# A change to a kernel

A Trainium2 kernel in Tile for eight cores. Each change is traced through the code before it is run; then its result is given, and at the end why.

## The inputs

From the reference program:

~~~python
D_MODEL = 2048
BATCH = 1
SEQ = 256
DEPTH = 1
HEAD_DIM = 128
A_Q_HEADS = 8
A_KV_HEADS = 2
A_REP = A_Q_HEADS // A_KV_HEADS
WINDOW = 128
BLOCK = 128
B_HEADS = 4
D_FF = 5632
ROPE_THETA = 10000.0
EPS = 1e-6
NEG_INF = -1e30
A_Q = A_Q_HEADS * HEAD_DIM
A_KV = A_KV_HEADS * HEAD_DIM
A_WIDTH = A_Q
B_QK = B_HEADS * 2 * HEAD_DIM
B_V = B_HEADS * 2 * HEAD_DIM
B_WIDTH = B_V
GATE_W = 2 * D_MODEL
W_IN_COLS = A_Q + 2 * A_KV + 2 * B_QK + B_V + GATE_W
SPLITS = tuple(np.cumsum([A_Q, A_KV, A_KV, B_QK, B_QK, B_V, D_MODEL])[:].tolist())
kernel_name = "hybrid_gated_window_gqa_diff_attn_macaron"
_drawn_inputs = setup_float32
def setup_float32(seed: int = 0) -> dict:
    key = jax.random.key(0)
    ks = jax.random.split(key, 24)
    L = DEPTH
    def nrm(k, shape, fan_in):
        return jax.random.normal(k, shape, jnp.float32) * (fan_in ** -0.5)
    def gain(k, dim):
        return 1.0 + 0.05 * jax.random.normal(k, (L, dim), jnp.float32)
    return {
        "x": jax.random.normal(ks[0], (BATCH, SEQ, D_MODEL), jnp.float32),
        "ffn1_pre_g": gain(ks[1], D_MODEL),
        "ffn1_w_gate": nrm(ks[2], (L, D_MODEL, D_FF), D_MODEL),
        "ffn1_w_up": nrm(ks[3], (L, D_MODEL, D_FF), D_MODEL),
        "ffn1_w_down": nrm(ks[4], (L, D_FF, D_MODEL), D_FF),
        "ffn1_post_g": gain(ks[5], D_MODEL),
        "mix_pre_g": gain(ks[6], D_MODEL),
        "w_in": nrm(ks[7], (L, D_MODEL, W_IN_COLS), D_MODEL),
        "gate_bias": 0.01 * jax.random.normal(ks[8], (L, GATE_W), jnp.float32),
        "sink_logit": 0.5 * jax.random.normal(ks[9], (L, A_Q_HEADS), jnp.float32),
        "lambda_q1": 0.1 * jax.random.normal(ks[10], (L, HEAD_DIM), jnp.float32),
        "lambda_k1": 0.1 * jax.random.normal(ks[11], (L, HEAD_DIM), jnp.float32),
        "lambda_q2": 0.1 * jax.random.normal(ks[12], (L, HEAD_DIM), jnp.float32),
        "lambda_k2": 0.1 * jax.random.normal(ks[13], (L, HEAD_DIM), jnp.float32),
        "subln_g": gain(ks[14], 2 * HEAD_DIM),
        "w_proj_a": nrm(ks[15], (L, A_WIDTH, D_MODEL), A_WIDTH),
        "w_proj_b": nrm(ks[16], (L, B_WIDTH, D_MODEL), B_WIDTH),
        "w_out": nrm(ks[17], (L, D_MODEL, D_MODEL), D_MODEL),
        "mix_post_g": gain(ks[18], D_MODEL),
        "ffn2_pre_g": gain(ks[19], D_MODEL),
        "ffn2_w_gate": nrm(ks[20], (L, D_MODEL, D_FF), D_MODEL),
        "ffn2_w_up": nrm(ks[21], (L, D_MODEL, D_FF), D_MODEL),
        "ffn2_w_down": nrm(ks[22], (L, D_FF, D_MODEL), D_FF),
        "ffn2_post_g": gain(ks[23], D_MODEL),
    }
def setup_float32(seed=0):
    import zlib
    import numpy as np
    out = dict(_drawn_inputs(seed))
    spreads = {}
    factors = {'gate_bias': 8.0, 'sink_logit': 8.0, 'ffn2_post_g': 3.646}
    for name, (base, spread) in spreads.items():
        noise = np.random.default_rng([zlib.crc32(name.encode()), seed]).standard_normal(out[name].shape)
        drawn = base * np.exp(spread * noise) if base else spread * noise
        out[name] = __import__('jax').numpy.asarray(drawn.astype(out[name].dtype))
    for name, factor in factors.items():
        out[name] = (out[name] * factor).astype(out[name].dtype)
    return out
def setup_inputs():
    return {k: jnp.asarray(v).astype(jnp.bfloat16) for k, v in setup_float32(0).items()}
~~~

## The kernel

This version passes the check below. Parts that the changes do not touch are left out, as marked.

~~~python
import math
import ml_dtypes
import numpy as np
from concourse import bass, mybir
BF = mybir.dt.bfloat16
F32 = mybir.dt.float32
I32 = mybir.dt.int32
ACTF = mybir.ActivationFunctionType
OP = mybir.AluOpType
AX = mybir.AxisListType
GROUPS = [list(range(8))]
D = 2048
EPS = 1e-6
SCALE = 128.0**-0.5
LAM_INIT = 0.8 - 0.6 * math.exp(0.0)
def input_shard_spec():
    ax = ("core_a", "core_b", "hbm")
    spec = {}
    for n in ("ffn1", "ffn2"):
        spec[n + "_w_gate"] = (None, None, ax)
        spec[n + "_w_up"] = (None, None, ax)
        spec[n + "_w_down"] = (None, ax, None)
    spec["w_proj_a"] = (None, None, ax)
    spec["w_proj_b"] = (None, None, ax)
    spec["w_out"] = (None, ax, None)
# ... lines 26 to 32 stand in the diff
    q, k = i[:, None], i[None, :]
    m = np.zeros((128, 2, 256), np.float32)
# ... lines 35 to 60 stand in the diff
        def big(shape=(128, 512), dt=F32):
# ... lines 62 to 78 stand in the diff
        )
        nc.gpsimd.dma_start(
            out=rows[98:100, :], in_=gb[0, bass.ds(pid * 256 + D, 256)].rearrange("(a p) -> a p", p=128)
        )
# ... lines 83 to 167 stand in the diff
        def gain(i):
            return gcol[:, i * 16 : (i + 1) * 16].unsqueeze(2).to_broadcast([128, 16, 16])
        xT = wp.tile([128, 16, 256], BF, tag="xTwq", name="xT")
# ... lines 171 to 179 stand in the diff
                for X in range(2):
                    c0 = (4 * j + kk) * 128
                    nc.tensor.transpose(
                        tp[:, kk, X * 128 : (X + 1) * 128], xs[:, X, c0 : c0 + 128], ident
                    )
            if j % 2 == 0:
# ... lines 186 to 203 stand in the diff
                    accum_out=sst[:, X, j : j + 1],
# ... lines 205 to 214 stand in the diff
            nc.tensor.matmul(
                rbp[:, X * 128 : (X + 1) * 128], lhsT=rx[:], rhs=identf, start=(X == 0), stop=(X == 1),
                skip_group_check=True,
# ... lines 218 to 223 stand in the diff
        for X in range(2):
            nc.vector.tensor_copy(out=xres[X][:], in_=xop[:, :, X * 16 : (X + 1) * 16])
        hT = [ap.tile([128, 256], BF, name=f"hT{i}") for i in range(6)]
# ... lines 227 to 231 left out
        def up_weight(grp, bank, g, kb):
            j, kk = kb // 4, kb % 4
# ... lines 234 to 238 left out
        def silu(bank_ps, i, c0, n, rbs):
            p0, p1 = (0, 1) if i < 5 else (0, 0)
            np_ = 128 if i < 5 else 64
            us = slice(0, 128) if i < 5 else slice(64, 128)
            gs = slice(0, np_)
            gate, upv = bank_ps[gs, p0, :], bank_ps[us, p1, :]
            if rbs is not None:
                zg = rp.tile([128, 256], BF, tag="zg", name="zg")
                zu = rp.tile([128, 256], BF, tag="zu", name="zu")
                nc.vector.tensor_tensor(out=zg[gs, 0:n], in0=gate, in1=rbs[gs, :], op=OP.mult)
                nc.vector.tensor_tensor(out=zu[gs, 0:n], in0=upv, in1=rbs[us, :], op=OP.mult)
                gate, upv = zg[gs, 0:n], zu[gs, 0:n]
            elif i == 5:
                zu = rp.tile([128, 256], BF, tag="zu", name="zu")
# ... lines 253 to 259 stand in the diff
            )
            nc.vector.tensor_tensor(out=hT[i][gs, c0 : c0 + n], in0=ww[gs, 0:n], in1=upv, op=OP.mult)
        def ffn_up(rhs_of, c0, n, rbs):
            for grp in range(2):
                blocks = up_blocks(grp)
                banks = [big((128, 2, n)) for _ in range(3)]
                for kb in range(16):
                    for bank, g, i in blocks:
                        nc.tensor.matmul(
                            banks[bank][:, g, :],
                            lhsT=up_weight(grp, bank, g, kb),
                            rhs=rhs_of(kb),
                            start=(kb == 0 and g == 0),
                            stop=(kb == 15 and (g == 1 or i == 5)),
                            skip_group_check=True,
                        )
# ... lines 276 to 292 stand in the diff
            ps = [big() for _ in range(4)]
            for k in range(kfirst):
                for n in range(4):
                    nc.tensor.matmul(ps[n][:], lhsT=lhs_of(k), rhs=rhs_of(k, n), start=(k == 0), stop=False)
# ... lines 297 to 305 left out
        def down(X, fsb):
            mm_rows(
# ... lines 308 to 311 left out
                fsb,
                3 if X == 0 else 0,
            )
        def a2a(cc, recv, fsb, sem, piece):
            cs = slice(piece * 1024, (piece + 1) * 1024)
# ... lines 317 to 383 stand in the diff
            def relayout(dst, src):
                for j in range(4):
                    nc.vector.tensor_copy(
# ... lines 387 to 481 stand in the diff
            nc.vector.tensor_reduce(out=sm[:, 0:2], in_=sc, axis=AX.X, op=OP.max)
            nc.vector.tensor_scalar(
                out=sm[:, 2:4], in0=sm[:, 0:2], scalar1=sink[:, 0:1], scalar2=-1.0, op0=OP.max, op1=OP.mult
# ... lines 485 to 503 left out
            for k in range(2):
                for q in range(2):
                    nc.tensor.transpose(
                        tA[:, k, q * 128 : (q + 1) * 128], pA[:, q, k * 128 : (k + 1) * 128], ident
                    )
            pAT = scr2[:, 512:1024].rearrange("p (a b) -> p a b", a=2)
            nc.vector.tensor_copy(out=pAT, in_=tA[:])
# ... lines 511 to 522 stand in the diff
            nc.tensor.matmul(lps[:], lhsT=onesf[:], rhs=lp[:, 0:2], start=True, stop=True)
            nc.scalar.activation(out=lp[:, 2:4], in_=lps[:], func=ACTF.Exp)
            nc.vector.scalar_tensor_tensor(
                out=lp[:, 4:5], in0=lp[:, 2:3], scalar=LAM_INIT, in1=lp[:, 3:4], op0=OP.add, op1=OP.subtract
            )
# ... lines 528 to 534 stand in the diff
            nc.vector.tensor_reduce(out=sb[:, 0:2], in_=sB[:], axis=AX.X, op=OP.max)
            nc.vector.tensor_scalar(
                out=sb[:, 2:4], in0=sb[:, 0:2], scalar1=-SCALE, scalar2=None, op0=OP.mult
# ... lines 538 to 546 left out
            t1 = scr2[:, 1536:2048].bitcast(F32)
# ... lines 548 to 554 left out
            tB = small([128, 2, 128], BF)
            for k in range(2):
                nc.tensor.transpose(tB[:, k, :], pB[:, k * 128 : (k + 1) * 128], ident)
            pBT = scr2[:, 2304:2560].rearrange("p (a b) -> p a b", a=2)
            nc.vector.tensor_copy(out=pBT, in_=tB[:])
# ... lines 560 to 570 stand in the diff
            )
            tO = small([128, 2, 128], BF)
            oBs = ap.tile([128, 2, 128], BF, name="oBs")
            for m in range(2):
                nc.tensor.transpose(tO[:, m, :], oBn[:, m * 128 : (m + 1) * 128], ident)
                nc.vector.tensor_scalar(
# ... lines 577 to 583 stand in the diff
                out=hb[:], in0=gcol[:, 96:100], scalar1=0.5, scalar2=None, op0=OP.mult
            )
            for c in range(4):
                gp = big((128, 256))
                for kb in range(16):
                    nc.tensor.matmul(
                        gp[:], lhsT=wgt[:, kb, c * 128 : (c + 1) * 128],
# ... lines 591 to 598 stand in the diff
            mT = ap.tile([128, 2, 256], BF, name="mT")
            pA_ps = big((128, 2, 256))
            for c in range(2):
                for k in range(8):
                    nc.tensor.matmul(
                        pA_ps[:, c, :], lhsT=wpa[:, k, c * 128 : (c + 1) * 128], rhs=oaa[:, k, :],
# ... lines 605 to 610 left out
            for X in range(2):
# ... lines 612 to 620 left out
                nc.vector.scalar_tensor_tensor(
                    out=uB[:, :, ts_], in0=tg[:, 2:4, ts_], scalar=1.0, in1=pB_ps[:], op0=OP.add, op1=OP.mult
                )
# ... lines 624 to 630 stand in the diff
        recv2 = [shared(f"sh_kv{X}", [128, D]) for X in range(2)]
        yall = [shared(t, [128, 8, 256]) for t in ("sh_oa", "sh_ob")]
        with tc.collective(
            replica_groups=GROUPS,
            shared_outs=[recv[0][:], recv[1][:], hall2[:], recv2[0][:], recv2[1][:], yall[0][:], yall[1][:]],
            sems=12,
        ) as cc:
            s = cc.sems
# ... lines 639 to 645 left out
                )
            wout(0, fsb[0])
            a2a(cc, recv[0], fsb[0], s[0], 0)
# ... lines 649 to 663 stand in the diff
            a2a(cc, recv2[0], fsb[0], s[7], 1)
# ... lines 665 to 671 stand in the diff
                ty = small([128, 2, 128], BF)
                for j in range(2):
                    nc.tensor.transpose(ty[:, j, :], yb[:, j, :, :].rearrange("p t k -> p (t k)"), ident)
# ... lines 675 to 685 left out
~~~

## The check

Each version is built for the chip and then run in the instruction-level simulator with its race detector on. The run must end, and the outputs must be finite and agree with the reference within bounds. A version can fail by a data race, a semaphore race, a deadlock, NaN or inf, wrong values, a read of memory that it has not written, or a refusal by the build. The simulator fills memory that was never written with NaN and refuses most reads of bytes that still belong to an earlier tile. Tile gives a tile its slot at its first write; tiles of one tag take their slots in the order in which the code first writes them, while other ready work may be reordered; a deadlock over slots is found when the kernel is built.

## Change 1, to the kernel above

~~~diff
--- before.py
+++ after.py
@@ -26,7 +26,7 @@
     spec["sink_logit"] = (None, ax)
     return spec
 def _bf16_table():
-    t = np.zeros((128, 128 + 16 + 512), np.float32)
+    t = np.zeros((128, 128 + 16 + 512 + 384), np.float32)
     t[:, 0:128] = np.eye(128)
     t[:, 128:144] = (np.arange(128)[:, None] % 16) == np.arange(16)[None, :]
     i = np.arange(128)
@@ -35,26 +35,31 @@
     m[:, 0, 128:256] = np.where(k <= q, 0.0, -1e30)
     m[:, 1, 0:128] = np.where(k >= q, 0.0, -1e30)
     t[:, 144:656] = m.reshape(128, 512)
+    t[:, 656:1040] = _rope_table()
     return t.astype(ml_dtypes.bfloat16)
-def _f32_table():
+def _rope_table():
     pos = np.arange(256, dtype=np.float32)
     inv = (10000.0 ** (-np.arange(0, 128, 2, dtype=np.float32) / 128)).astype(np.float32)
     ang = pos[:, None] * inv[None, :]
-    cs = np.stack([np.cos(ang), np.sin(ang), -np.sin(ang)], 1)
-    cs = cs.reshape(2, 128, 3, 64).transpose(1, 0, 2, 3)
-    return np.ascontiguousarray(
-        np.concatenate([cs.reshape(128, 384), np.eye(128)], 1).astype(np.float32)
-    )
+    cs = np.stack([np.cos(ang), -np.sin(ang), np.sin(ang)], 1)
+    return cs.reshape(2, 128, 3, 64).transpose(1, 0, 2, 3).reshape(128, 384)
 def kernel(tc, ins, outs):
     nc = tc.nc
     out = outs[0]
     pid = nc.partition_id()
     bft = nc.inline_tensor(_bf16_table(), name="bft")
-    f32t = nc.inline_tensor(_f32_table(), name="f32t")
+    f32t = nc.inline_tensor(np.eye(128, dtype=np.float32), name="f32t")
+    def after(one, other, sync=False):
+        cls = mybir.DependencyClass.Sync if sync else mybir.DependencyClass.NoSync
+        tc.add_manual_dep(
+            one.ins, other.ins.name, mybir.DependencyInfo(cls, mybir.DependencyReason.DATA), reason="order"
+        )
+        return one
     with (
         tc.sbuf_pool(name="w", bufs=1) as wp,
         tc.sbuf_pool(name="act", bufs=1) as ap,
         tc.sbuf_pool(name="rot", bufs=2) as rp,
+        tc.sbuf_pool(name="one", bufs=1) as rq,
         tc.psum_pool(name="big", bufs=6) as pb,
         tc.psum_pool(name="small", bufs=2) as psm,
     ):
@@ -62,17 +67,27 @@
             return pb.tile(list(shape), dt, tag="big", name="big")
         def small(shape, dt=F32):
             return psm.tile(list(shape), dt, tag="small", name="small")
-        bfc = ap.tile([128, 656], BF, name="bfc")
-        nc.scalar.dma_start(out=bfc[:], in_=bft[:, :])
+        bfc = ap.tile([128, 144], BF, name="bfc")
+        nc.scalar.dma_start(out=bfc[:], in_=bft[:, 0:144])
         ident = bfc[:, 0:128]
         sel = bfc[:, 128:144]
-        mask = bfc[:, 144:656]
+        rows1 = ap.tile([16, 128], BF, name="rows1")
+        nc.scalar.dma_start(out=rows1[:], in_=ins["ffn1_pre_g"][0].rearrange("(a p) -> a p", p=128))
+        xo = ap.tile([128, D], BF, tag="fsb1", name="xo")[0:32, :]
+        for X in range(2):
+            nc.gpsimd.dma_start(
+                out=xo[X * 16 : (X + 1) * 16, :], in_=ins["x"][0, bass.ds(pid * 16 + X * 128, 16), :]
+            )
+        identf_t = ap.tile([128, 128], F32, name="identf")
+        nc.gpsimd.dma_start(out=identf_t[:], in_=f32t[:, :])
+        identf = identf_t[:]
         rows = ap.tile([106, 128], BF, name="rows")
-        vecs = ["ffn1_pre_g", "ffn1_post_g", "mix_pre_g", "mix_post_g", "ffn2_pre_g", "ffn2_post_g"]
+        vecs = ["ffn1_post_g", "mix_pre_g", "mix_post_g", "ffn2_pre_g", "ffn2_post_g"]
         for i, v in enumerate(vecs):
             nc.gpsimd.dma_start(
-                out=rows[i * 16 : (i + 1) * 16, :], in_=ins[v][0].rearrange("(a p) -> a p", p=128)
-            )
+                out=rows[(i + 1) * 16 : (i + 2) * 16, :], in_=ins[v][0].rearrange("(a p) -> a p", p=128)
+            )
+        nc.gpsimd.dma_start(out=rows[0:16, :], in_=ins["ffn1_pre_g"][0].rearrange("(a p) -> a p", p=128))
         gb = ins["gate_bias"]
         nc.gpsimd.dma_start(
             out=rows[96:98, :], in_=gb[0, bass.ds(pid * 256, 256)].rearrange("(a p) -> a p", p=128)
@@ -83,85 +98,91 @@
         nc.gpsimd.dma_start(out=rows[100:102, :], in_=ins["subln_g"][0].rearrange("(a p) -> a p", p=128))
         for i, v in enumerate(["lambda_q1", "lambda_q2", "lambda_k1", "lambda_k2"]):
             nc.gpsimd.dma_start(out=rows[102 + i : 103 + i, :], in_=ins[v][0:1, :])
-        xo = ap.tile([128, D], BF, tag="fsb1", name="xo")[0:32, :]
-        for X in range(2):
-            nc.gpsimd.dma_start(
-                out=xo[X * 16 : (X + 1) * 16, :], in_=ins["x"][0, bass.ds(pid * 16 + X * 128, 16), :]
-            )
         sink = ap.tile([128, 1], BF, name="sink")
         nc.gpsimd.dma_start(out=sink[:], in_=ins["sink_logit"][0:1, 0:1].to_broadcast([128, 1]))
-        f32c = ap.tile([128, 512], F32, name="f32c")
-        nc.gpsimd.dma_start(out=f32c[:], in_=f32t[:, :])
-        rope = f32c[:, 0:384].rearrange("p (x c d) -> p x c d", x=2, c=3)
-        identf = f32c[:, 384:512]
+        mrt = ap.tile([128, 896], BF, name="mrt")
+        nc.gpsimd.dma_start(out=mrt[:], in_=bft[:, 144:1040])
+        mask = mrt[:, 0:512].rearrange("p (a b) -> p a b", a=2)
+        rope = mrt[:, 512:896].rearrange("p (x c d) -> p x c d", x=2, c=3)
         xs = wp.tile([128, 2, D], BF, tag="xwo", name="xs")
         wg1, wu1, w2 = {}, {}, {}
-        def load_up(n):
+        def up_loads(n):
             def view(w):
                 return ins[n + w][0].rearrange("(kb p) c -> p kb c", p=128)
             vg, vu = view("_w_gate"), view("_w_up")
+            todo = []
             for j in range(4):
                 ks = slice(4 * j, 4 * j + 4)
                 wg1[j] = wp.tile([128, 4, 384], BF, tag=f"wg1_{j}", name=f"wg1_{j}")
                 wu1[j] = wp.tile([128, 4, 384], BF, tag=f"wu1_{j}", name=f"wu1_{j}")
                 if n == "ffn1":
-                    nc.sync.dma_start(
-                        out=xs[:, :, j * 512 : (j + 1) * 512],
-                        in_=ins["x"][0, :, j * 512 : (j + 1) * 512].rearrange("(x p) c -> p x c", p=128),
-                    )
-                nc.sync.dma_start(out=wg1[j][:], in_=vg[:, ks, 0:384])
-                nc.sync.dma_start(out=wu1[j][:], in_=vu[:, ks, 0:384])
+                    todo.append(
+                        (
+                            xs[:, :, j * 512 : (j + 1) * 512],
+                            ins["x"][0, :, j * 512 : (j + 1) * 512].rearrange("(x p) c -> p x c", p=128),
+                        )
+                    )
+                todo.append((wg1[j][:], vg[:, ks, 0:384]))
+                todo.append((wu1[j][:], vu[:, ks, 0:384]))
             for j in range(4):
                 ks = slice(4 * j, 4 * j + 4)
                 w2[j] = wp.tile([128, 4, 704], BF, tag=f"w2_{j}", name=f"w2_{j}")
-                nc.sync.dma_start(out=w2[j][:, :, 0:320], in_=vg[:, ks, 384:704])
-                nc.sync.dma_start(out=w2[j][:, :, 384:704], in_=vu[:, ks, 384:704])
-                nc.gpsimd.tensor_copy(out=w2[j][:, :, 320:384], in_=w2[j][:, :, 640:704])
+                todo.append((w2[j][:, :, 0:320], vg[:, ks, 384:704]))
+                todo.append((w2[j][:, :, 384:704], vu[:, ks, 384:704], j))
+            return todo
+        def up_tail(j):
+            nc.gpsimd.tensor_copy(out=w2[j][:, :, 320:384], in_=w2[j][:, :, 640:704])
         wd = {}
-        def load_down(n):
+        def down_loads(n):
+            todo = []
             for j in range(3):
                 wd[j] = wp.tile([128, 2, D], BF, tag=f"wd{j}", name=f"wd{j}")
                 for i in range(2):
                     k = 2 * j + i
-                    if k == 5:
-                        nc.gpsimd.memset(wd[j][64:128, i, :], 0.0)
-                        nc.sync.dma_start(out=wd[j][0:64, i, :], in_=ins[n + "_w_down"][0, 640:704, :])
-                    else:
-                        nc.sync.dma_start(
-                            out=wd[j][:, i, :], in_=ins[n + "_w_down"][0, k * 128 : (k + 1) * 128, :]
-                        )
-        load_up("ffn1")
-        load_down("ffn1")
+                    np_ = 64 if k == 5 else 128
+                    todo.append((wd[j][0:np_, i, :], ins[n + "_w_down"][0, k * 128 : k * 128 + np_, :]))
+            nc.gpsimd.memset(wd[2][64:128, 1, :], 0.0)
+            return todo
+        def load(todo, n=None, trig=None):
+            for dst, src, *tail in todo[:n]:
+                d = nc.sync.dma_start(out=dst, in_=src)
+                if trig is not None:
+                    after(d, trig, sync=True)
+                for j in tail:
+                    up_tail(j)
+            if n is not None:
+                del todo[:n]
+        load(up_loads("ffn1"))
+        load(down_loads("ffn1"))
         wi = ins["w_in"]
-        def wcols(start, n):
-            return wi[0, :, bass.ds(start, n)].rearrange("(kb p) c -> p kb c", p=128)
+        def wcols(start, n, k0=0, k1=16):
+            return wi[0, k0 * 128 : k1 * 128, bass.ds(start, n)].rearrange("(kb p) c -> p kb c", p=128)
         wqkv = wp.tile([128, 16, 448], BF, name="wqkv")
-        nc.sync.dma_start(out=wqkv[:, :, 0:128], in_=wcols(pid * 128, 128))
-        nc.sync.dma_start(out=wqkv[:, :, 128:256], in_=wcols(pid * 128 + 2560, 128))
-        nc.sync.dma_start(out=wqkv[:, :, 256:384], in_=wcols(pid * 128 + 3584, 128))
-        nc.sync.dma_start(out=wqkv[:, :, 384:448], in_=wcols(pid * 64 + 1024, 64))
+        wqkv_loads = []
+        for k0 in (0, 8):
+            ks = slice(k0, k0 + 8)
+            wqkv_loads.append((wqkv[:, ks, 0:192], wcols(pid * 192, 192, k0, k0 + 8)))
+            wqkv_loads.append((wqkv[:, ks, 192:448], wcols(pid * 256 + 2560, 256, k0, k0 + 8)))
+        load(wqkv_loads, 3)
         ones = ap.tile([128, 128], BF, name="ones")
         nc.vector.memset(ones[:], 1.0)
         onesf = ap.tile([128, 128], F32, name="onesf")
         nc.vector.memset(onesf[:], 1.0)
-        def rsqrt(dst, src, n, scale, eps, parts=128):
+        mhalf = ap.tile([128, 1], F32, name="mhalf")
+        nc.vector.memset(mhalf[:], -0.5)
+        epst = ap.tile([128, 1], F32, name="epst")
+        nc.vector.memset(epst[:], EPS)
+        act_state = {}
+        def act_tables(name, last):
+            act_state["set"] = after(nc.scalar.preload_act_table_set(name), last)
+        def rsqrt(dst, src, n, scale, parts=128):
             v = rp.tile([128, 16], F32, tag="nr_v", name="nr_v")[0:parts, 0:n]
-            i = rp.tile([128, 16], I32, tag="nr_i", name="nr_i")[0:parts, 0:n]
-            y = rp.tile([128, 16], F32, tag="nr_y", name="nr_y")[0:parts, 0:n]
-            b = rp.tile([128, 16], F32, tag="nr_b", name="nr_b")[0:parts, 0:n]
-            ve = nc.vector
-            ve.tensor_scalar(out=v, in0=src, scalar1=scale, scalar2=eps, op0=OP.mult, op1=OP.add)
-            ve.tensor_scalar(
-                out=i, in0=v.bitcast(I32), scalar1=1, scalar2=None, op0=OP.arith_shift_right
-            )
-            ve.tensor_scalar(
-                out=y.bitcast(I32), in0=i, scalar1=-1.0, scalar2=float(0x5F3759DF), op0=OP.mult, op1=OP.add
-            )
-            for it in range(3):
-                o = dst if it == 2 else y
-                ve.tensor_tensor(out=b, in0=y, in1=y, op=OP.mult)
-                ve.scalar_tensor_tensor(out=b, in0=b, scalar=-0.5, in1=v, op0=OP.mult, op1=OP.mult)
-                ve.scalar_tensor_tensor(out=o, in0=b, scalar=1.5, in1=y, op0=OP.add, op1=OP.mult)
+            i1 = nc.scalar.activation(out=v, in_=src, func=ACTF.Ln, scale=scale, bias=epst[0:parts, :])
+            i2 = nc.scalar.activation(out=dst, in_=v, func=ACTF.Exp, scale=-0.5)
+            after(i1, act_state["set"])
+            after(i2, act_state["set"])
+            act_state["ln"] = i2
+            return i2
         def bc(ap2, shape):
             return ap2.to_broadcast(list(shape))
         gcol = ap.tile([128, 106], F32, name="gcol")
@@ -171,9 +192,10 @@
         sst = ap.tile([128, 2, 4], F32, name="sst")
         r0 = ap.tile([128, 2], F32, name="r0")
         rb = ap.tile([128, 256], F32, name="rb")
-        gps = small([128, 106], BF)
-        nc.tensor.transpose(gps[:], rows[:], ident[0:106, 0:106])
-        nc.vector.tensor_copy(out=gcol[:], in_=gps[:])
+        gp1 = small([128, 16], BF)
+        nc.tensor.transpose(gp1[:], rows1[:], ident[0:16, 0:16])
+        g1col = ap.tile([128, 16], F32, name="g1col")
+        nc.vector.tensor_copy(out=g1col[:], in_=gp1[:])
         for j in range(4):
             tp = small([128, 4, 256], BF)
             for kk in range(4):
@@ -186,18 +208,18 @@
                 nc.vector.tensor_tensor(
                     out=xT[:, 4 * j : 4 * j + 4, :],
                     in0=tp[:],
-                    in1=gcol[:, 4 * j : 4 * j + 4].unsqueeze(2).to_broadcast([128, 4, 256]),
+                    in1=g1col[:, 4 * j : 4 * j + 4].unsqueeze(2).to_broadcast([128, 4, 256]),
                     op=OP.mult,
                 )
             else:
                 for kk in range(4):
                     kb = 4 * j + kk
                     nc.scalar.activation(
-                        out=xT[:, kb, :], in_=tp[:, kk, :], func=ACTF.Copy, scale=gcol[:, kb : kb + 1]
+                        out=xT[:, kb, :], in_=tp[:, kk, :], func=ACTF.Copy, scale=g1col[:, kb : kb + 1]
                     )
             for X in range(2):
-                jk = rp.tile([128, 512], BF, tag="junk", name="junk")
-                nc.scalar.activation(
+                jk = rq.tile([128, 512], BF, tag="junk", name="junk")
+                lastsq = nc.scalar.activation(
                     out=jk[:],
                     in_=xs[:, X, j * 512 : (j + 1) * 512],
                     func=ACTF.Square,
@@ -205,10 +227,11 @@
                 )
         ssum = ap.tile([128, 2], F32, name="ssum")
         nc.vector.tensor_reduce(out=ssum[:], in_=sst[:], axis=AX.X, op=OP.add)
-        rsqrt(r0[:], ssum[:], 2, 1.0 / D, EPS)
+        act_tables("natural_log_exp_and_others", lastsq)
+        act_tables("exp_and_others", rsqrt(r0[:], ssum[:], 2, 1.0 / D))
         rbp = small([128, 256])
         for X in range(2):
-            rx = rp.tile([128, 128], F32, tag="rx", name="rx")
+            rx = rq.tile([128, 128], F32, tag="rx", name="rx")
             nc.vector.tensor_scalar(
                 out=rx[:], in0=onesf[:], scalar1=r0[:, X : X + 1], scalar2=None, op0=OP.mult
             )
@@ -218,6 +241,9 @@
             )
         nc.vector.tensor_copy(out=rb[:], in_=rbp[:])
         xres = [ap.tile([128, 16, 16], F32, name=f"xres{X}") for X in range(2)]
+        gps = small([128, 106], BF)
+        nc.tensor.transpose(gps[:], rows[:], ident[0:106, 0:106])
+        nc.vector.tensor_copy(out=gcol[:], in_=gps[:])
         xop = small([128, 16, 32], BF)
         for kb in range(16):
             nc.tensor.transpose(xop[:, kb, :], xo[:, kb * 128 : (kb + 1) * 128], ident[0:32, 0:32])
@@ -253,7 +279,9 @@
                 nc.scalar.activation(out=zu[gs, 0:n], in_=upv, func=ACTF.Copy)
                 upv = zu[gs, 0:n]
             th = rp.tile([128, 256], BF, tag="th", name="th")
-            nc.scalar.activation(out=th[gs, 0:n], in_=gate, func=ACTF.Tanh, scale=0.5)
+            t = nc.scalar.activation(out=th[gs, 0:n], in_=gate, func=ACTF.Tanh, scale=0.5)
+            after(t, act_state["set"])
+            act_state["tanh"] = t
             ww = rp.tile([128, 256], BF, tag="ww", name="ww")
             nc.vector.scalar_tensor_tensor(
                 out=ww[gs, 0:n], in0=th[gs, 0:n], scalar=1.0, in1=gate, op0=OP.add, op1=OP.mult
@@ -276,17 +304,26 @@
                 for b in range(3):
                     silu(banks[b], grp * 3 + b, c0, n, rbs)
         ffn_up(lambda kb: xT[:, kb, :], 0, 256, rb[:])
+        act_tables("natural_log_exp_and_others", act_state["tanh"])
         wqb = wp.tile([128, 16, 256], BF, tag="xTwq", name="wqb")
-        nc.sync.dma_start(out=wqb[:], in_=wcols((pid // 2) * 256 + 1536, 256))
+        wqb_loads = [
+            (wqb[:, k : k + 8, :], wcols((pid // 2) * 256 + 1536, 256, k, k + 8)) for k in (0, 8)
+        ]
         wgt = wp.tile([128, 16, 512], BF, name="wgt")
-        nc.sync.dma_start(out=wgt[:, :, 0:256], in_=wcols(pid * 256 + 4608, 256))
-        nc.sync.dma_start(out=wgt[:, :, 256:512], in_=wcols(pid * 256 + 4608 + D, 256))
+        wgt_loads = [
+            (wgt[:, k : k + 8, g * 256 : (g + 1) * 256], wcols(pid * 256 + 4608 + g * D, 256, k, k + 8))
+            for g in (0, 1)
+            for k in (0, 8)
+        ]
         wpa = wp.tile([128, 8, 256], BF, name="wpa")
         wpb = wp.tile([128, 8, 256], BF, name="wpb")
-        nc.sync.dma_start(out=wpa[:], in_=ins["w_proj_a"][0].rearrange("(kb p) c -> p kb c", p=128))
-        nc.sync.dma_start(out=wpb[:], in_=ins["w_proj_b"][0].rearrange("(kb p) c -> p kb c", p=128))
         wo = wp.tile([128, 2, D], BF, tag="xwo", name="wo")
-        nc.sync.dma_start(out=wo[:], in_=ins["w_out"][0].rearrange("(kb p) c -> p kb c", p=128))
+        wp_loads = [
+            (wpa[:], ins["w_proj_a"][0].rearrange("(kb p) c -> p kb c", p=128)),
+            (wpb[:], ins["w_proj_b"][0].rearrange("(kb p) c -> p kb c", p=128)),
+            (wo[:, 0, :], ins["w_out"][0, 0:128, :]),
+            (wo[:, 1, :], ins["w_out"][0, 128:256, :]),
+        ]
         def shared(tag, shape):
             return ap.tile(list(shape), BF, tag=tag, name=tag)
         def mm_rows(X, lhs_of, rhs_of, nk, fsb, kfirst=0):
@@ -317,67 +354,111 @@
             inc = cc.remote_dma_broadcast_einops(
                 recv[:, cs], fsb[:, cs], remote_sem=sem, rearrange="R (S t) f -> S (R t) f"
             )
+            trig = cc.last_trigger
             cc.wait_inc(sem, inc, acquire=[recv[:, cs]])
+            return trig
         def ag(cc, dst, src, sem, pat="R p f -> S p R f"):
             inc = cc.remote_dma_broadcast_einops(dst, src, remote_sem=sem, repeat=pat)
+            trig = cc.last_trigger
             cc.wait_inc(sem, inc, acquire=[dst])
-        def sumsq_r(src, scale):
-            sq = rp.tile([128, 16, 16], BF, tag="sq", name="sq")
-            nc.scalar.activation(out=sq[:], in_=src, func=ACTF.Square)
-            ms = small([128, 16])
-            for kb in range(16):
-                nc.tensor.matmul(ms[:], lhsT=ones[:], rhs=sq[:, kb, :], start=(kb == 0), stop=(kb == 15))
-            r = rp.tile([128, 16], F32, tag="r", name="r")
-            rsqrt(r[:], ms[:], 16, scale / D, EPS)
-            return r[:].unsqueeze(1).to_broadcast([128, 16, 16])
-        def residual(X, recv, g_post, alpha, coef):
+            return trig
+        def reduced(recv):
             fp = small([128, 16, 16])
             for kb in range(16):
                 nc.tensor.matmul(
                     fp[:, kb, :], lhsT=recv[:, kb * 128 : (kb + 1) * 128], rhs=sel,
                     start=(kb == 0), stop=(kb == 15), skip_group_check=True,
                 )
+            return fp
+        def over_kb(r):
+            return r.unsqueeze(1).to_broadcast([128, 16, 16])
+        s0 = [ap.tile([128, 16], F32, name=f"s0_{X}") for X in range(2)]
+        def res_stats(X):
+            sq = rq.tile([128, 16, 16], BF, tag="sq0", name="sq0")
+            nc.gpsimd.tensor_tensor(out=sq[:], in0=xres[X][:], in1=xres[X][:], op=OP.mult)
+            ms = small([128, 16])
+            for kb in range(16):
+                nc.tensor.matmul(ms[:], lhsT=ones[:], rhs=sq[:, kb, :], start=(kb == 0), stop=(kb == 15))
+            nc.vector.tensor_copy(out=s0[X][:], in_=ms[:])
+        def residual(X, recv, g_post, alpha, coef, g_pre=None):
+            c = coef * alpha
+            fp = reduced(recv)
+            sq = rq.tile([128, 16, 3, 16], BF, tag="sq", name="sq")
+            nq = 3 if g_pre is not None else 1
+            nc.scalar.activation(out=sq[:, :, 0, :], in_=fp[:], func=ACTF.Square)
             fg = rp.tile([128, 16, 16], F32, tag="fg", name="fg")
             nc.vector.tensor_tensor(out=fg[:], in0=fp[:], in1=gain(g_post), op=OP.mult)
-            rbc = sumsq_r(fp[:], alpha * alpha)
+            if nq == 3:
+                nc.scalar.activation(out=sq[:, :, 2, :], in_=fg[:], func=ACTF.Square)
+                nc.vector.tensor_tensor(out=sq[:, :, 1, :], in0=fg[:], in1=xres[X][:], op=OP.mult)
+            ms = small([128, 3, 16])
+            for kb in range(16):
+                nc.tensor.matmul(
+                    ms[:, 0:nq, :], lhsT=ones[:], rhs=sq[:, kb, 0:nq, :], start=(kb == 0), stop=(kb == 15)
+                )
+            r = rp.tile([128, 16], F32, tag="r", name="r")
+            rsqrt(r[:], ms[:, 0, :], 16, alpha * alpha / D)
+            if nq == 3:
+                u = rp.tile([128, 16], F32, tag="u", name="u")
+                v = rp.tile([128, 16], F32, tag="v", name="v")
+                nc.vector.scalar_tensor_tensor(
+                    out=u[:], in0=ms[:, 2, :], scalar=0.5 * c, in1=r[:], op0=OP.mult, op1=OP.mult
+                )
+                nc.vector.tensor_tensor(out=u[:], in0=u[:], in1=ms[:, 1, :], op=OP.add)
+                nc.vector.scalar_tensor_tensor(
+                    out=u[:], in0=u[:], scalar=2.0 * c, in1=r[:], op0=OP.mult, op1=OP.mult
+                )
+                nc.vector.tensor_tensor(out=v[:], in0=u[:], in1=s0[X][:], op=OP.add)
+                r2 = rp.tile([128, 16], F32, tag="r2", name="r2")
+                rsqrt(r2[:], v[:], 16, 1.0 / D)
             nc.vector.scalar_tensor_tensor(
-                out=fg[:], in0=fg[:], scalar=coef * alpha, in1=rbc, op0=OP.mult, op1=OP.mult
+                out=fg[:], in0=fg[:], scalar=c, in1=over_kb(r[:]), op0=OP.mult, op1=OP.mult
             )
             nc.vector.tensor_tensor(out=xres[X][:], in0=xres[X][:], in1=fg[:], op=OP.add)
-        def next_norm(X, g_pre):
-            hg = rp.tile([128, 16, 16], F32, tag="hg", name="hg")
+            if nq == 1:
+                return None
+            hg = rq.tile([128, 16, 16], F32, tag="hg", name="hg")
             nc.vector.tensor_tensor(out=hg[:], in0=xres[X][:], in1=gain(g_pre), op=OP.mult)
-            rbc = sumsq_r(xres[X][:], 1.0)
             h = ap.tile([128, 256], BF, tag=f"hsend{X}", name=f"hsend{X}")
             nc.vector.tensor_tensor(
-                out=h[:].rearrange("p (k t) -> p k t", k=16), in0=hg[:], in1=rbc, op=OP.mult
+                out=h[:].rearrange("p (k t) -> p k t", k=16), in0=hg[:], in1=over_kb(r2[:]), op=OP.mult
             )
             return h
+        for X in range(2):
+            res_stats(X)
         fsb = [ap.tile([128, D], BF, tag=f"fsb{X}", name=f"fsb{X}") for X in range(2)]
         recv = [shared(f"sh_r{X}", [128, D]) for X in range(2)]
         hall = shared("sh_h", [128, 16, 256])
-        kva = [shared(f"sh_kv{X}", [128, 8, 320]) for X in range(2)]
+        kva = [shared(f"sh_ka{X}", [128, 1536]) for X in range(2)]
+        kvb = [shared(f"sh_kv{X}", [128, D]) for X in range(2)]
         oaa = shared("sh_oa", [128, 8, 256])
         oba = shared("sh_ob", [128, 8, 256])
         with tc.collective(
             replica_groups=GROUPS,
-            shared_outs=[recv[0][:], recv[1][:], hall[:], kva[0][:], kva[1][:], oaa[:], oba[:]],
-            sems=10,
+            shared_outs=[t[:] for t in (*recv, hall, *kva, *kvb, oaa, oba)],
+            sems=12,
         ) as cc:
             s = cc.sems
             down(0, fsb[0])
             a2a(cc, recv[0], fsb[0], s[0], 0)
-            a2a(cc, recv[0], fsb[0], s[1], 1)
+            tr = a2a(cc, recv[0], fsb[0], s[1], 1)
+            load(wqkv_loads, trig=tr)
+            load(wqb_loads, 1, tr)
             down(1, fsb[1])
-            residual(0, recv[0], 1, 0.5, 0.5)
-            h = next_norm(0, 2)
-            a2a(cc, recv[1], fsb[1], s[2], 0)
-            ag(cc, hall[:, 0:8, :], h[:], s[4])
-            a2a(cc, recv[1], fsb[1], s[3], 1)
-            residual(1, recv[1], 1, 0.5, 0.5)
-            h = next_norm(1, 2)
-            ag(cc, hall[:, 8:16, :], h[:], s[5])
-            load_up("ffn2")
+            tr = a2a(cc, recv[1], fsb[1], s[2], 0)
+            load(wqb_loads, trig=tr)
+            h = residual(0, recv[0], 1, 0.5, 0.5, 2)
+            tr = ag(cc, hall[:, 0:8, :], h[:], s[4])
+            load(wgt_loads, 2, tr)
+            tr = a2a(cc, recv[1], fsb[1], s[3], 1)
+            load(wgt_loads, 1, tr)
+            h = residual(1, recv[1], 1, 0.5, 0.5, 2)
+            tr = ag(cc, hall[:, 8:16, :], h[:], s[5])
+            load(wgt_loads, 1, tr)
+            act_tables("exp_and_others", act_state["ln"])
+            for X in range(2):
+                res_stats(X)
+            up2 = up_loads("ffn2")
             hc = wp.tile([128, 16, 256], BF, tag="wd0", name="hc")
             scr = wp.tile([128, 4096], BF, tag="wd1", name="scr")
             scr2 = wp.tile([128, 4096], BF, tag="wd2", name="scr2")
@@ -387,95 +468,93 @@
                         out=dst[:, 4 * j : 4 * j + 4, :].rearrange("p k (r t) -> p k r t", r=8),
                         in_=src[:, :, 64 * j : 64 * j + 64].rearrange("p r (k t) -> p k r t", k=4),
                     )
-            qaT = ap.tile([128, 256], BF, name="qaT")
-            def do_rope(dst, src, cos, sin, nsin, H, shape):
-                t1 = rp.tile([128, 256], F32, tag="rp1", name="rp1")[:, 0 : H * 128]
-                t2 = rp.tile([128, 256], F32, tag="rp2", name="rp2")[:, 0 : H * 128]
+            def do_rope(dst, src, H, tab):
+                t1 = rq.tile([128, 512], BF, tag="rp1", name="rp1")[:, 0 : H * 128]
+                t2 = rq.tile([128, 512], BF, tag="rp2", name="rp2")[:, 0 : H * 128]
                 t1 = t1.rearrange("p (h c d) -> p h c d", h=H, c=2)
                 t2 = t2.rearrange("p (h c d) -> p h c d", h=H, c=2)
+                def t(c):
+                    return tab[:, c, :].unsqueeze(1).to_broadcast([128, H, 64])
                 nc.vector.tensor_tensor(
-                    out=t1, in0=src, in1=cos.unsqueeze(2).to_broadcast([128, H, 2, 64]), op=OP.mult
-                )
-                nc.vector.tensor_tensor(out=t2[:, :, 0, :], in0=src[:, :, 1, :], in1=nsin, op=OP.mult)
-                nc.vector.tensor_tensor(out=t2[:, :, 1, :], in0=src[:, :, 0, :], in1=sin, op=OP.mult)
+                    out=t1, in0=src, in1=t(0).unsqueeze(2).to_broadcast([128, H, 2, 64]), op=OP.mult
+                )
+                nc.vector.tensor_tensor(out=t2[:, :, 0, :], in0=src[:, :, 1, :], in1=t(1), op=OP.mult)
+                nc.vector.tensor_tensor(out=t2[:, :, 1, :], in0=src[:, :, 0, :], in1=t(2), op=OP.mult)
                 nc.vector.tensor_tensor(out=dst, in0=t1, in1=t2, op=OP.add)
-            def rope_of(X, c, H):
-                return rope[:, X, c, :].unsqueeze(1).to_broadcast([128, H, 64])
             for X in range(2):
                 relayout(hc[:, :, X * 128 : (X + 1) * 128], hall[:, X * 8 : (X + 1) * 8, :])
                 ps = big((128, 448))
                 for kb in range(16):
                     nc.tensor.matmul(
-                        ps[:], lhsT=hc[:, kb, X * 128 : (X + 1) * 128], rhs=wqkv[:, kb, :], start=(kb == 0), stop=(kb == 15)
-                    )
-                pay = ap.tile([128, 320], BF, name=f"pay{X}")
-                nc.scalar.activation(out=pay[:, 128:320], in_=ps[:, 256:448], func=ACTF.Copy)
-                qk = rp.tile([128, 256], BF, tag="qk", name="qk")
-                do_rope(
-                    qk[:].rearrange("p (h c d) -> p h c d", h=2, c=2),
-                    ps[:, 0:256].rearrange("p (h c d) -> p h c d", h=2, c=2),
-                    rope_of(X, 0, 2), rope_of(X, 1, 2), rope_of(X, 2, 2), 2, None,
-                )
-                tp = small([128, 256], BF)
-                for i in range(2):
-                    nc.tensor.transpose(
-                        tp[:, i * 128 : (i + 1) * 128], qk[:, i * 128 : (i + 1) * 128], ident
-                    )
-                nc.vector.tensor_copy(out=pay[:, 0:128], in_=tp[:, 128:256])
-                nc.scalar.activation(
-                    out=qaT[:, X * 128 : (X + 1) * 128], in_=tp[:, 0:128], func=ACTF.Copy
-                )
-                ag(cc, kva[X][:], pay[:], s[6 + X])
+                        ps[:], lhsT=hc[:, kb, X * 128 : (X + 1) * 128], rhs=wqkv[:, kb, :],
+                        start=(kb == 0), stop=(kb == 15),
+                    )
+                pay = ap.tile([128, 448], BF, name=f"pay{X}")
+                nc.scalar.activation(out=pay[:, 192:448], in_=ps[:, 192:448], func=ACTF.Copy)
+                nc.vector.tensor_copy(out=pay[:, 0:192], in_=ps[:, 0:192])
+                ag(cc, kvb[X][:].rearrange("p (r c) -> p r c", r=8), pay[:, 192:448], s[6 + X])
+                tr = ag(cc, kva[X][:].rearrange("p (r c) -> p r c", r=8), pay[:, 0:192], s[8 + X])
+                if X == 0:
+                    load(wp_loads, 2, tr)
+                else:
+                    load(wp_loads, 2, tr)
+                    load(up2, 3, tr)
             hq = ap.tile([128, 16, 128], BF, tag="fsb0", name="hq")
             nc.vector.tensor_copy(out=hq[:], in_=hc[:, :, bass.ds((pid % 2) * 128, 128)])
-            rown = ap.tile([128, 3, 64], F32, name="rown")
+            rown = ap.tile([128, 3, 64], BF, name="rown")
             nc.vector.tensor_copy(
-                out=rown[:], in_=f32c[:, bass.ds((pid % 2) * 192, 192)].rearrange("p (c d) -> p c d", c=3)
+                out=rown[:],
+                in_=mrt[:, bass.ds((pid % 2) * 192 + 512, 192)].rearrange("p (c d) -> p c d", c=3),
             )
             qps = big((128, 256))
             for kb in range(16):
                 nc.tensor.matmul(
-                    qps[:], lhsT=hq[:, kb, :], rhs=wqb[:, kb, :],
-                    start=(kb == 0), stop=(kb == 15),
-                )
-            qb = rp.tile([128, 256], BF, tag="qk", name="qk")
-            def own(c):
-                return rown[:, c, :].unsqueeze(1).to_broadcast([128, 2, 64])
-            do_rope(
-                qb[:].rearrange("p (h c d) -> p h c d", h=2, c=2),
-                qps[:].rearrange("p (h c d) -> p h c d", h=2, c=2),
-                own(0), own(1), own(2), 2, None,
-            )
+                    qps[:], lhsT=hq[:, kb, :], rhs=wqb[:, kb, :], start=(kb == 0), stop=(kb == 15)
+                )
+            qraw = rq.tile([128, 256], BF, tag="qraw", name="qraw")
+            nc.scalar.activation(out=qraw[:], in_=qps[:], func=ACTF.Copy)
+            qb = rq.tile([128, 256], BF, tag="qk", name="qk")
+            def hcd(a, H):
+                return a.rearrange("p (h c d) -> p h c d", h=H, c=2)
+            do_rope(hcd(qb[:], 2), hcd(qraw[:], 2), 2, rown[:])
             tq = small([128, 256], BF)
             for i in range(2):
                 nc.tensor.transpose(tq[:, i * 128 : (i + 1) * 128], qb[:, i * 128 : (i + 1) * 128], ident)
             qbT = ap.tile([128, 256], BF, name="qbT")
             nc.scalar.activation(out=qbT[:], in_=tq[:], func=ACTF.Copy)
-            kvb = scr[:, 0:1024].rearrange("p (a b c) -> p a b c", a=2, b=2)
-            kar = ap.tile([128, 2, 2, 64], BF, name="kar")
-            va = ap.tile([128, 2, 2, 64], BF, name="va")
+            allT = ap.tile([128, 2, 4, 128], BF, name="allT")
+            va = ap.tile([128, 2, 128], BF, name="va")
+            vb = scr[:, 0:512].rearrange("p (x c) -> p x c", x=2)
             for X in range(2):
-                nc.vector.tensor_copy(out=kar[:, X], in_=kva[X][:, bass.ds((pid // 4) * 2, 2), 256:320])
-                nc.vector.tensor_copy(out=va[:, X], in_=kva[X][:, bass.ds((pid // 4) * 2 + 4, 2), 256:320])
-                nc.vector.tensor_copy(out=kvb[:, X], in_=kva[X][:, bass.ds((pid // 2) * 2, 2), 0:256])
-            kr = ap.tile([128, 2, 2, 64], BF, name="kr")
-            do_rope(kr[:], kar[:], rope[:, :, 0, :], rope[:, :, 1, :], rope[:, :, 2, :], 2, None)
-            tk = small([128, 256], BF)
-            for X in range(2):
-                nc.tensor.transpose(
-                    tk[:, X * 128 : (X + 1) * 128], kr[:, X].rearrange("p a b -> p (a b)"), ident
-                )
-            kaT = ap.tile([128, 256], BF, name="kaT")
-            nc.scalar.activation(out=kaT[:], in_=tk[:], func=ACTF.Copy)
+                raw = rq.tile([128, 512], BF, tag="raw", name="raw")
+                nc.vector.tensor_copy(out=raw[:, 256:512], in_=kvb[X][:, bass.ds((pid // 2) * 256, 256)])
+                nc.vector.tensor_copy(out=raw[:, 0:128], in_=kva[X][:, bass.ds(pid * 128, 128)])
+                nc.vector.tensor_copy(
+                    out=raw[:, 128:256], in_=kva[X][:, bass.ds((pid // 4) * 128 + 1024, 128)]
+                )
+                nc.scalar.activation(
+                    out=vb[:, X], in_=kvb[X][:, bass.ds((pid // 2) * 256 + 1024, 256)], func=ACTF.Copy
+                )
+                nc.scalar.activation(
+                    out=va[:, X], in_=kva[X][:, bass.ds((pid // 4) * 128 + 1280, 128)], func=ACTF.Copy
+                )
+                rot = rq.tile([128, 512], BF, tag="rot", name="rot")
+                do_rope(hcd(rot[:], 4), hcd(raw[:], 4), 4, rope[:, X])
+                tk = small([128, 512], BF)
+                for i in range(4):
+                    nc.tensor.transpose(
+                        tk[:, i * 128 : (i + 1) * 128], rot[:, i * 128 : (i + 1) * 128], ident
+                    )
+                nc.vector.tensor_copy(out=allT[:, X].rearrange("p a b -> p (a b)"), in_=tk[:])
             sA = big((128, 2, 256))
             for q in range(2):
                 nc.tensor.matmul(
-                    sA[:, q, :], lhsT=qaT[:, q * 128 : (q + 1) * 128], rhs=kaT[:],
+                    sA[:, q, :], lhsT=allT[:, q, 0, :], rhs=allT[:, :, 1, :],
                     start=(q == 0), stop=(q == 1), skip_group_check=True,
                 )
             sc = scr[:, 2048:3072].bitcast(F32).rearrange("p (a b) -> p a b", a=2)
             nc.vector.scalar_tensor_tensor(
-                out=sc, in0=sA[:], scalar=SCALE, in1=mask.rearrange("p (a b) -> p a b", a=2),
+                out=sc, in0=sA[:], scalar=SCALE, in1=mask,
                 op0=OP.mult, op1=OP.add,
             )
             sm = ap.tile([128, 16], F32, name="sm")
@@ -511,12 +590,13 @@
             oA = big((128, 256))
             for k in range(2):
                 nc.tensor.matmul(
-                    oA[:], lhsT=va[:, k].rearrange("p a b -> p (a b)"), rhs=pAT[:, k, :],
+                    oA[:], lhsT=va[:, k], rhs=pAT[:, k, :],
                     start=(k == 0), stop=(k == 1),
                 )
             oAs = ap.tile([128, 256], BF, name="oAs")
             nc.scalar.activation(out=oAs[:], in_=oA[:], func=ACTF.Copy)
-            ag(cc, oaa[:], oAs[:], s[8])
+            tr = ag(cc, oaa[:], oAs[:], s[10])
+            load(up2, 2, tr)
             lp = ap.tile([128, 8], F32, name="lp")
             nc.vector.tensor_tensor(out=lp[:, 0:2], in0=gcol[:, 102:104], in1=gcol[:, 104:106], op=OP.mult)
             lps = small([128, 2])
@@ -528,7 +608,7 @@
             sB = big((128, 2, 256))
             for m in range(2):
                 nc.tensor.matmul(
-                    sB[:, m, :], lhsT=qbT[:, m * 128 : (m + 1) * 128], rhs=kvb[:, :, m, 0:128],
+                    sB[:, m, :], lhsT=qbT[:, m * 128 : (m + 1) * 128], rhs=allT[:, :, 2 + m, :],
                     start=(m == 0), stop=(m == 1), skip_group_check=True,
                 )
             sb = ap.tile([128, 16], F32, name="sb")
@@ -560,11 +640,14 @@
             oB = big((128, 256))
             for k in range(2):
                 nc.tensor.matmul(
-                    oB[:], lhsT=pBT[:, k, :], rhs=kvb[:, k, :, 128:256], start=(k == 0), stop=(k == 1)
+                    oB[:], lhsT=pBT[:, k, :], rhs=vb[:, k], start=(k == 0), stop=(k == 1)
                 )
             jb = scr2[:, 2560:2816]
             nc.scalar.activation(out=jb, in_=oB[:], func=ACTF.Square, accum_out=sb[:, 9:10])
-            rsqrt(sb[:, 10:11], sb[:, 9:10], 1, 1.0 / 256, EPS)
+            nc.vector.tensor_scalar(
+                out=sb[:, 11:12], in0=sb[:, 9:10], scalar1=1.0 / 256, scalar2=EPS, op0=OP.mult, op1=OP.add
+            )
+            nc.gpsimd.tensor_tensor(out=sb[:, 10:11], in0=sb[:, 11:12], in1=mhalf[:], op=OP.pow)
             oBn = scr2[:, 2816:3072]
             nc.vector.tensor_scalar(
                 out=oBn, in0=oB[:], scalar1=sb[:, 10:11], scalar2=1.0 - LAM_INIT, op0=OP.mult, op1=OP.mult
@@ -577,7 +660,8 @@
                     out=oBs[:, m, :], in0=tO[:, m, :], scalar1=gcol[:, 100 + m : 101 + m], scalar2=None,
                     op0=OP.mult,
                 )
-            ag(cc, oba[:], oBs[:].rearrange("p a b -> p (a b)"), s[9])
+            tr = ag(cc, oba[:], oBs[:].rearrange("p a b -> p (a b)"), s[11])
+            load(up2, 8, tr)
             tg = scr[:, 1024:2048].rearrange("p (a b) -> p a b", a=4)
             hb = ap.tile([128, 4], F32, name="hb")
             nc.vector.tensor_scalar(
@@ -591,8 +675,11 @@
                         rhs=hc[:, kb, :],
                         start=(kb == 0), stop=(kb == 15),
                     )
-                nc.scalar.activation(
-                    out=tg[:, c, :], in_=gp[:], func=ACTF.Tanh, scale=0.5, bias=hb[:, c : c + 1]
+                act_state["tanh"] = after(
+                    nc.scalar.activation(
+                        out=tg[:, c, :], in_=gp[:], func=ACTF.Tanh, scale=0.5, bias=hb[:, c : c + 1]
+                    ),
+                    act_state["set"],
                 )
             uA = scr[:, 3072:3584].rearrange("p (a b) -> p a b", a=2)
             uB = scr[:, 3584:4096].rearrange("p (a b) -> p a b", a=2)
@@ -624,7 +711,8 @@
                 nc.vector.tensor_tensor(
                     out=mT[:, :, ts_], in0=uA[:, :, ts_], in1=uB[:, :, ts_], op=OP.add
                 )
-        load_down("ffn2")
+        down2 = down_loads("ffn2")
+        act_tables("natural_log_exp_and_others", act_state["tanh"])
         fsb = [ap.tile([128, D], BF, tag=f"fsb{X}", name=f"fsb{X}") for X in range(2)]
         recv = [shared(f"sh_r{X}", [128, D]) for X in range(2)]
         hall2 = shared("sh_h", [128, 16, 256])
@@ -649,15 +737,19 @@
             a2a(cc, recv[0], fsb[0], s[1], 1)
             wout(1, fsb[1])
             a2a(cc, recv[1], fsb[1], s[2], 0)
-            a2a(cc, recv[1], fsb[1], s[3], 1)
+            tr = a2a(cc, recv[1], fsb[1], s[3], 1)
+            load(up2, 1, tr)
             for X in range(2):
-                residual(X, recv[X], 3, 0.5, 1.0)
-                h = next_norm(X, 4)
-                ag(cc, hall2[:, X * 8 : (X + 1) * 8, :], h[:], s[4 + X])
+                h = residual(X, recv[X], 3, 0.5, 1.0, 4)
+                tr = ag(cc, hall2[:, X * 8 : (X + 1) * 8, :], h[:], s[4 + X])
+                load(up2, 1 if X == 0 else 99, tr)
+            load(down2, trig=tr)
+            act_tables("exp_and_others", act_state["ln"])
             for X in range(2):
                 ffn_up(
                     lambda kb: hall2[:, X * 8 : (X + 1) * 8, kb * 16 : (kb + 1) * 16], X * 128, 128, None
                 )
+            act_tables("natural_log_exp_and_others", act_state["tanh"])
             fsb = [ap.tile([128, D], BF, tag=f"fsb{X}", name=f"fsb{X}") for X in range(2)]
             down(0, fsb[0])
             a2a(cc, recv2[0], fsb[0], s[6], 0)
@@ -665,7 +757,7 @@
             down(1, fsb[1])
             def finish(X):
                 residual(X, recv2[X], 5, 0.5, 0.5)
-                yb = rp.tile([128, 2, 16, 8], BF, tag="yb", name="yb")
+                yb = rq.tile([128, 2, 16, 8], BF, tag="yb", name="yb")
                 nc.vector.tensor_copy(
                     out=yb[:], in_=xres[X][:].rearrange("p (k j) t -> p j t k", j=2)
                 )
~~~

### Trace

1. Hunks in order.
- `_bf16_table` grows to 1040 columns, with rope in 656:1040. `f32t` becomes `np.eye(128)`.
- `after` adds manual edges, and pool `one` (`rq`, bufs=1) is new.
- `bfc` shrinks to 144 columns. `rows1`, `identf_t` and `mrt` appear, and `xo` loads earlier.
- Loads become lists that are issued after triggers.
- `rsqrt` becomes Ln then Exp on ScalarE, with table preloads.
- `g1col` serves the first norm, and the `gps` transpose moves later.
- `res_stats` and a merged `residual` replace `sumsq_r` and `next_norm`.
- The QKV split becomes 192+256 columns per core, with tags `sh_ka` and `sh_kv` and semaphores 6 to 9.
- Rope moves after the gather, in bf16. `allT`, `va` and `vb` feed attention.
- The sub-norm uses `pow` on GpSimd. Tail and `yb` are adjusted.

2. Constants. 128+16+512+384 = 1040. `mrt` takes `bft[:, 144:1040]`, 896 columns: mask 0:512, rope 512:896. The rope order is now cos, -sin, sin. `do_rope` uses `t(0)` for cos, `t(1)` on the first half of `t2` (times the second half of src) and `t(2)` on the second. The first half is a·cos - b·sin and the second b·cos + a·sin. `rown` starts at 512 or 704, and 704+192 = 896. All agree.

3. Are all 106 rows of `rows` written before the transpose? The five vectors land at `(i + 1) * 16`: 16:32 up to 80:96. `ffn1_pre_g` fills 0:16, `gate_bias` 96:100, `subln_g` 100:102, lambdas 102:106. The gains 1 to 5 keep their meaning. The first norm reads `g1col`, which comes from `rows1` [16,128] through `ident[0:16, 0:16]`. `gcol` is written before `gain(...)`, `lp` or `hb` reads it in program order.

4. Are any load lists left short?
- `wqkv_loads` has 4 entries: 3 at once, then the last under `load(wqkv_loads, trig=tr)`.
- `wqb_loads` has 2: one, then the rest.
- `wgt_loads` has 4: 2, 1, 1.
- `wp_loads` has 4: 2 and 2.
- `up2` has 8 + 8 = 16: 3, 2, 8, 1, 1, then `99` takes the last one. Running totals are 3, 5, 13, 14, 15, 16.
- `down2` has 6 and is loaded whole.

Entry 9 is `(w2[0] up, ..., 0)`, so `up_tail(0)` follows the DMA that fills 384:704 and copies 640:704 into 320:384. Entries 11, 13 and 15 do the same for j = 1, 2, 3. `w2` was rebound by `up_loads("ffn2")`, after the last `ffn1` use in program order. The k=5 half of `wd[2]` gets its memset on 64:128 and the DMA on 0:64. Every byte has a writer.

5. Can the trigger edges make a cycle? `after(d, trig, sync=True)` ties a DMA to `cc.last_trigger`, always traced earlier. The ffn2 up_tail copies wait on such DMAs. Slots: `wqb` takes `xTwq` after `xT`'s last matmul, `wo` takes `xwo` after `xs`, and the ffn2 `wd` tiles take the slots of `hc`, `scr`, `scr2` after the last readers of those tiles. All edges point forward in the text, and no cycle shows.

6. Single-buffer tags. `raw`, `rot`, `rp1`, `rp2` for X=0 are consumed by `tk` before X=1 needs them. `sq0` for X=1 waits on the 16 matmuls of X=0. In `residual`, `fp` and `ms` take the two `small` slots; `fp` is read by the Square and by `fg`, neither waiting on a third `small` tile. The moved `gps` follows `rbp` and precedes `xop`, and its inputs need neither. No slot waits on itself.

7. Table sets. Ln follows the set with both ln and exp; Tanh follows `exp_and_others`. The Trainium skill's ScalarE page puts exp and ln together in `natural_log_exp_and_others`, and tanh beside exp in `exp_and_others`. It also warns that a missing function gives garbage without a fault. Trips:
- `lastsq`, ln set, `rsqrt`, exp set, Tanh of `ffn_up`.
- ln set, two residuals, exp set after `act_state["ln"]`, gate Tanh.
- ln set for the mix residuals, exp set, ffn2 Tanh.
- ln set for `finish`.

Each Ln and Tanh carries an edge to its set. The softmax and lambda Exp carry none, but both sets hold exp. Could an earlier Tanh slip past the next preload, which names only the last Tanh? The page says a compiler pass puts a load before every activation that needs one, so that costs time rather than values.

8. `rsqrt` values: exp(-0.5·ln(scale·src + EPS)), with `epst` memset before first use. PSUM source `ms[:, 0, :]` is legal for ScalarE.

9. Merged norm. `sq` holds f², f·g·x and (fg)² in slots 0, 1, 2. `u` = ms2·0.5c·r, then + ms1, then ·2c·r, giving c²r²Σfg² + 2crΣfgx. Adding `s0` = Σx² gives the sum after the update. Is `s0` fresh? The first `res_stats` pair precedes the first collective; the second follows both mixer-input residuals and precedes the `w_out` ones. `finish` has no `g_pre` and returns early with nq = 1. Each VectorE instruction takes at most one of its inputs from PSUM. One `start` at kb=0 covers all columns of `ms`.

10. Column map. Core r supplies w_in columns 192r to 192r+191, so `kva` holds columns 0:1536 flat: Q at `pid * 128`, K at 1024+(pid//4)·128, V at 1280+(pid//4)·128, last end 1536. `kvb` holds 2560:4608: K at (pid//2)·256, V at +1024, last end 2048. For core 5: Q 640:768, K 1152:1280, B K 512:768, B V 1536:1792. `pay` is written in both parts, 0:192 and 192:448, before each gather.

11. `allT[:, X]` holds q, k, kB0, kB1. `sA` takes `allT[:, q, 0, :]` against `allT[:, :, 1, :]`, 256 keys. `sB` takes 2+m. `va[:, k]` is keys by 128 and `vb[:, k]` keys by 256. `tk` is 1024 bytes, within a bank.

12. Semaphores and reuse. The first collective uses 0 to 11 once each under `sems=12`. `recv2` reuses `sh_kv` at [128, D], as large as `kvb`, and belongs to the second collective. Each `wait_inc` acquires the destination its gather fills.

13. Sub-norm: `sb[:, 11:12]` is written by VectorE, then GpSimd raises it to `mhalf`. All operands are SBUF, so the PSUM ban on GpSimd does not bite. The Trainium skill does not say whether `pow` is accepted there. Whether left-out lines use column 11 cannot be seen.

14. Space. Growth includes `sh_ka` 6144, `mrt` 1792, `raw`, `rot` and `qraw` 2560; reductions include `f32c` 2048, `bfc` 1024, `sh_kv` 2048 and several halved rotating tags. Net growth is about 2 KiB, and the full total cannot be formed.

15. Weighing. No traced line fails. The riskiest new access is the flat dynamic slicing of `kva` and `kvb`, closed by `wcols(pid * 192, ...)` and `wcols(pid * 256 + 2560, ...)`, which make gathered column equal weight column. Remaining doubt lies with GpSimd `pow`, the table preload and bf16 rounding. The forecast is a pass.

Verdict before the run: it passes the check (chance of passing: 77 in 100).

### Result

The version passed the check.

## Why change 1 passed

A near version read memory that it had not written, or went out of bounds:

~~~text
concourse.bass_interp.WorkerFailure: Worker process crashed during simulation: 1 (exit code 1), 2 (exit code 1), 3 (exit code 1), 4 (exit code 1), 5 (exit code 1), 6 (exit code 1), 7 (exit code 1), 8 (exit code 1)
Worker 1 raised RuntimeError: Attempt to read data for sbuf tensor w2_2_874 (id: 136) accessed memory that's potentially conflicting with
- w2_2_157 (line 129, id: 24)
(The other workers' errors are in this exception's `raised`, and on stderr.)
~~~

From that version to this one:

~~~diff
--- before.py
+++ after.py
@@ -129,9 +129,8 @@
                 w2[j] = wp.tile([128, 4, 704], BF, tag=f"w2_{j}", name=f"w2_{j}")
                 todo.append((w2[j][:, :, 0:320], vg[:, ks, 384:704]))
-                todo.append((w2[j][:, :, 384:704], vu[:, ks, 384:704]))
+                todo.append((w2[j][:, :, 384:704], vu[:, ks, 384:704], j))
             return todo
-        def up_tails():
-            for j in range(4):
-                nc.gpsimd.tensor_copy(out=w2[j][:, :, 320:384], in_=w2[j][:, :, 640:704])
+        def up_tail(j):
+            nc.gpsimd.tensor_copy(out=w2[j][:, :, 320:384], in_=w2[j][:, :, 640:704])
         wd = {}
         def down_loads(n):
@@ -146,12 +145,13 @@
             return todo
         def load(todo, n=None, trig=None):
-            for dst, src in todo[:n]:
+            for dst, src, *tail in todo[:n]:
                 d = nc.sync.dma_start(out=dst, in_=src)
                 if trig is not None:
                     after(d, trig, sync=True)
+                for j in tail:
+                    up_tail(j)
             if n is not None:
                 del todo[:n]
         load(up_loads("ffn1"))
-        up_tails()
         load(down_loads("ffn1"))
         wi = ins["w_in"]
@@ -712,5 +712,4 @@
                     out=mT[:, :, ts_], in0=uA[:, :, ts_], in1=uB[:, :, ts_], op=OP.add
                 )
-        up_tails()
         down2 = down_loads("ffn2")
         act_tables("natural_log_exp_and_others", act_state["tanh"])
~~~

The easiest place to break was the copy `w2[j][:, :, 320:384]` from `w2[j][:, :, 640:704]` for the second FFN. Its source bytes come only from the `vu` half of each `w2` load, and `up2` is now issued in parts.

Before the point where the near version called `up_tails()`, the printed calls had issued 3 + 2 + 8 = 13 of 16 entries. Eight are `wg1`/`wu1`; the other five are both halves for j = 0 and 1 and only the gate half for j = 2. So the copy for j = 2 read columns of a tile whose `vu` load came later in the code, while the slot's bytes there were still those of the ffn1 tile. The message names exactly this pair: `w2_2_874` against `w2_2_157`. By the same count j = 3 had neither half loaded; no run shows that case.

Here a third item, `j`, rides with the `vu` entry, and `up_tail(j)` runs right after `nc.sync.dma_start`, so every copy is traced after its writer. The earlier kernel was protected by doing both loads and the copy together in `load_up`. The deciding rule: a read traced before its write has no writer to wait for, and, by the message and the task's check, most reads of bytes that still belong to an earlier tile are refused.

The trace in hindsight. Step 4 decided it: it totalled the issues as "3, 5, 13, 14, 15, 16" and saw that `up_tail(0)` follows the DMA that fills 384:704, with j = 1, 2, 3 alike. Those totals recount. Step 15 ranked the flat slicing of `kva` and `kvb` as riskiest, though the near version broke at the copy step 4 closed. Step 13's doubt about `pow` is settled for the build and simulator only; the pass does not show whether a Tanh slipped past a preload, which was step 7's doubt; a chip was not run. Step 7 rested partly on a compiler pass, and step 14 on a total that was not formed.

To carry over. When a block of loads is turned into a list issued in parts, count how many entries are issued before each on-chip copy that reads their destination, and check that the copy is traced after its own load for every index.
